# A change to a kernel

A Trainium2 kernel in raw Bass. Each change is traced through the code before it is run; then its result is given, and at the end why.

## The inputs

From the reference program:

~~~python
D_MODEL = 1024
BATCH = 1
SEQ = 256
DEPTH = 2
GRID_W = 64
CTX_LEN = 256
NA_HEADS = 8
NA_HEAD_DIM = 64
NA_WIDTH = NA_HEADS * NA_HEAD_DIM
NA_KR_MAX = 8
NA_KC = 16
SC_WIDTH = D_MODEL - NA_WIDTH
SC_CONV_W = 3
IN_WIDTH = 3 * NA_WIDTH + 3 * SC_WIDTH
CONF_CONV_W = 31
N_EXPERTS = 16
N_GROUPS = 4
EXPERTS_PER_GROUP = N_EXPERTS // N_GROUPS
TOP_K = 2
EXPERT_FF = 512
N_EVEN = (DEPTH + 1) // 2
N_ODD = DEPTH // 2
EPS = 1e-6
kernel_name = "hybrid_natten_shortconv_conformer_grouped_moe_dit"
SPLITS = [NA_WIDTH, 2 * NA_WIDTH, 3 * NA_WIDTH, 3 * NA_WIDTH + SC_WIDTH, 3 * NA_WIDTH + 2 * SC_WIDTH]
_drawn_inputs = setup_inputs
def setup_inputs(seed: int = 0) -> dict:
    key = jax.random.key(seed)
    ks = iter(jax.random.split(key, 32))
    nrm = lambda shape, s: jax.random.normal(next(ks), shape, jnp.float32) * s
    d = D_MODEL
    return {
        "x": nrm((BATCH, SEQ, d), 1.0),
        "c": nrm((BATCH, d), 1.0),
        "ctx": nrm((BATCH, CTX_LEN, d), 1.0),
        "c_ctx": nrm((d,), 1.0),
        "norm1_g": 1.0 + nrm((DEPTH, d), 0.02),
        "norm2_g": 1.0 + nrm((DEPTH, d), 0.02),
        "w_mod": nrm((DEPTH, d, 6 * d), 0.5 * d ** -0.5),
        "b_mod": nrm((DEPTH, 6 * d), 0.02),
        "na_w_in": nrm((N_EVEN, d, IN_WIDTH), d ** -0.5),
        "na_rpb": nrm((N_EVEN, NA_HEADS, 2 * NA_KR_MAX - 1, 2 * NA_KC - 1), 0.02),
        "sc_conv_w": nrm((N_EVEN, SC_CONV_W, SC_WIDTH), SC_CONV_W ** -0.5),
        "ab_w_out": nrm((N_EVEN, d, d), d ** -0.5),
        "cf_pw1_w": nrm((N_ODD, d, 2 * d), d ** -0.5),
        "cf_pw1_b": nrm((N_ODD, 2 * d), 0.02),
        "cf_dw_w": nrm((N_ODD, CONF_CONV_W, d), CONF_CONV_W ** -0.5),
        "cf_dw_b": nrm((N_ODD, d), 0.02),
        "cf_ln_g": 1.0 + nrm((N_ODD, d), 0.02),
        "cf_ln_b": nrm((N_ODD, d), 0.02),
        "cf_pw2_w": nrm((N_ODD, d, d), d ** -0.5),
        "cf_pw2_b": nrm((N_ODD, d), 0.02),
        "router_w": nrm((d, N_EXPERTS), d ** -0.5),
        "router_b": nrm((N_EXPERTS,), 0.01),
        "moe_w1": nrm((DEPTH, N_EXPERTS, d, EXPERT_FF), d ** -0.5),
        "moe_w3": nrm((DEPTH, N_EXPERTS, d, EXPERT_FF), d ** -0.5),
        "moe_w2": nrm((DEPTH, N_EXPERTS, EXPERT_FF, d), EXPERT_FF ** -0.5),
        "final_g": 1.0 + nrm((d,), 0.02),
    }
def setup_inputs(seed=0):
    import zlib
    import numpy as np
    out = dict(_drawn_inputs(seed))
    spreads = {}
    factors = {'na_rpb': 64.0,
     'cf_pw1_b': 5.407,
     'cf_ln_g': 16.992,
     'cf_ln_b': 7.218,
     'cf_pw2_b': 13.894,
     'final_g': 8.093}
    for name, (base, spread) in spreads.items():
        noise = np.random.default_rng([zlib.crc32(name.encode()), seed]).standard_normal(out[name].shape)
        drawn = base * np.exp(spread * noise) if base else spread * noise
        out[name] = __import__('jax').numpy.asarray(drawn.astype(out[name].dtype))
    for name, factor in factors.items():
        out[name] = (out[name] * factor).astype(out[name].dtype)
    return out
~~~

## The kernel

This version passes the check below. Parts that the changes do not touch are left out, as marked.

~~~python
from contextlib import ExitStack
import concourse.bass as bass
from concourse import mybir
F32 = mybir.dt.float32
F32R = mybir.dt.float32r
I32 = mybir.dt.int32
ALU = mybir.AluOpType
ACT = mybir.ActivationFunctionType
AX = mybir.AxisListType
P = 128
D = 1024
KC = D // P
# ... lines 13 to 15 left out
HALF = 512
# ... lines 17 to 23 left out
TAPS = 31
PAD = (TAPS - 1) // 2
EXPERTS = 16
GROUPS = 4
# ... lines 28 to 35 left out
RAW = 8
SPL = 6
# ... lines 38 to 40 left out
W_GROUP = PER_GROUP * W_EXPERT
MODS = 12
QUAD = 32
QW = D // 4
C_ID, C_TRI, C_ROW = 0, P, 2 * P
C_SLOT = C_ROW + TILES * P
# ... lines 47 to 50 left out
C_STACK = C_OFF + PER_GROUP ** 2
C_TOK = C_STACK + QUAD
C_N = C_TOK + NT
# ... lines 54 to 56 left out
SHIFTS = 4
STEPS = (TAPS + SHIFTS - 1) // SHIFTS
REP = SEQ + SHIFTS * (STEPS - 1)
UPAD = SEQ + 32
BA, BB, BC, BY, BT, BX = (0, 2), (1, 3), 3, 4, 6, 7
# ... lines 62 to 68 left out
def first_stream():
    out = []
    def mod(v):
        out.extend(("mod", v, k) for k in range(KC))
# ... lines 73 to 75 left out
    def among(name_cols, mods_, per):
        m = [("mod", v, k) for v in mods_ for k in range(KC)]
# ... lines 78 to 81 left out
        del out[first:]
        for i, u in enumerate(units):
            here = int((i + 1) * per) - int(i * per)
            out.extend(m[:here])
            del m[:here]
            out.append(u)
        out.extend(m)
    mod(0)
    mod(1)
    w("in", NA, NA)
    among([("in", 2 * NA, NA), ("in", 0, NA), ("in", 3 * NA + SC, SC), ("in", 3 * NA + 2 * SC, SC), ("in", 3 * NA, SC)],
# ... lines 93 to 98 stand in the diff
def second_stream():
    pw1, pw2 = [], []
    for c in range(0, D, BLOCK):
        pw1.extend(("w", "pw1", c, h) for h in range(DENSE))
# ... lines 103 to 109 stand in the diff
MOD_AT = [base + i for base, stream in ((0, FIRST), (SECOND_U, SECOND)) for i, u in enumerate(stream) if by_tensor(u)]
def tensor_count(u):
# ... lines 112 to 115 left out
W_FIRST = sum(u[0] == "w" for u in FIRST)
W_SECOND = sum(u[0] == "w" for u in SECOND)
MOE_U = (len(FIRST), SECOND_U + len(SECOND))
MOE_W = (W_FIRST, W_FIRST + GROUPS * W_GROUP + W_SECOND)
SECOND_W = W_FIRST + GROUPS * W_GROUP
SECOND_AT = [SECOND_U + i for i, u in enumerate(SECOND) if not by_tensor(u)]
assert W_GROUP % RAW == 0 and W_GROUP % SPL == 0
PER = {
    "w_rounded": (lambda L: W_GROUP, lambda L: MOE_W[L]),
    "w_used": (lambda L: W_GROUP, lambda L: MOE_W[L]),
    "unit_done": (lambda L: W_GROUP, lambda L: done_count(MOE_U[L] - 1)),
# ... lines 127 to 138 left out
    "x_added": (lambda L: 0, lambda L: 4 * L),
}
# ... lines 141 to 146 stand in the diff
            "xg_rest": 6, "picked": NT * PER_GROUP, "spread_T": 3, "spread_set": 3}
class Turn:
    def __init__(self, L, g, sems, spill=None, spill_raw=None, after=None):
        self.L, self.g, self.sems, self.spill, self.spill_raw, self.after = L, g, sems, spill, spill_raw, after or {}
    def wait(self, eng, name, k):
        if name in self.after:
            eng.wait_ge(self.sems[name], self.after[name] + k)
            return
        per, base = (f(self.L) for f in PER[name])
        if self.spill is None:
            eng.wait_ge(self.sems[name], self.g * per + (base + k))
        elif k <= 0:
            eng.wait_ge(self.sems[name], GROUPS * per + base + k)
        else:
            eng.wait_ge(self.spill[name], k)
    def sem(self, name):
        return (self.sems if self.spill is None else self.spill)[name]
    def loaded(self, eng, j):
        u = MOE_U[self.L] + j
        if self.spill is None:
            eng.wait_ge(self.sems["raw_in"][u % RAW], self.g * (16 * W_GROUP // RAW) + 16 * (u // RAW + 1))
        else:
            eng.wait_ge(self.spill_raw[u % RAW], 16 * (j // RAW + 1))
    def loaded_sem(self, j):
        u = MOE_U[self.L] + j
        return (self.sems["raw_in"] if self.spill is None else self.spill_raw)[u % RAW]
def program(nc, x, c, ctx, c_ctx, norm1_g, norm2_g, w_mod, b_mod, na_w_in, na_rpb, sc_conv_w, ab_w_out,
            cf_pw1_w, cf_pw1_b, cf_dw_w, cf_dw_b, cf_ln_g, cf_ln_b, cf_pw2_w, cf_pw2_b, router_w, router_b,
            moe_w1, moe_w3, moe_w2, final_g, consts, bias_scratch, mod_scratch, tok_scratch0, tok_scratch1, y_scratch0, y_scratch1, out):
    with ExitStack() as stack:
# ... lines 177 to 181 left out
        whi = sb("whi", [P, SPL, UNIT], F32R)
        wlo = sb("wlo", [P, SPL, UNIT], F32R)
        xres = sb("xres", [P, NT, D])
        mods_at = nc.sbuf_base
        mods = sb("mods", [P, 6 * D])
# ... lines 187 to 192 left out
        cst = sb("cst", [P, C_N])
        ones = sb("ones", [P, P])
        cols = sb("cols", [P, R_N])
        wq = sb("wq", [P, D // QUAD, STEPS])
# ... lines 197 to 222 left out
        dwsort = at("dwsort", [STEPS, SHIFTS * D], 8, base=mods_at)
# ... lines 224 to 290 left out
        ps = stack.enter_context(nc.psum_tensor("ps", [P, 8, HALF], F32))
        ident = cst[:, C_ID:C_ID + P]
# ... lines 293 to 306 left out
        mod_row = sem("mod_row")
        mod_out = [sem("mod_out0"), sem("mod_out1")]
# ... lines 309 to 311 left out
        rows_T = sem("rows_T")
# ... lines 313 to 359 left out
        y_clear = sem("y_clear")
# ... lines 361 to 386 left out
        taps_in = sem("taps_in")
# ... lines 388 to 396 left out
        sems = {"w_rounded": w_rounded, "w_used": w_used, "unit_done": unit_done, "xg_rounded": xg_rounded,
# ... lines 398 to 402 left out
        def spill_turn():
            return Turn(0, GROUPS, sems, spill, spill_raw)
        def wide_turn(i):
            return Turn(1, GROUPS - 1 + i, sems, after={n: v + i * ONE_WIDE[n] for n, v in AFTER_LOOP.items()})
# ... lines 407 to 423 left out
        def _(eng):
            def free(u):
                if u >= RAW:
                    last = u - RAW
                    if last in MOD_AT:
                        eng.wait_ge(tensor_unit, tensor_count(last))
                    else:
                        eng.wait_ge(unit_done, done_count(last))
# ... lines 432 to 445 left out
            def load_turn(tn, first):
                for j in range(W_GROUP):
                    slot = (MOE_U[tn.L] + j) % RAW
                    tn.wait(eng, "unit_done", j - RAW + 1)
                    if j < RAW and MOE_U[tn.L] + j - RAW in MOD_AT:
                        eng.wait_ge(tensor_unit, tensor_count(MOE_U[tn.L] + j - RAW))
# ... lines 452 to 462 left out
            def load_experts():
                with eng.Fori(0, GROUPS) as g:
                    load_turn(Turn(0, g, sems), g * PER_GROUP)
            def load_spill():
# ... lines 467 to 473 left out
                with eng.Else():
                    eng.nop()
                eng.end_ifs()
            def load_ordered():
                eng.wait_ge(flag_set, 2)
                for i in range(GROUPS):
                    first = eng.value_load(flag[0:1, 2 + i:3 + i], min_val=0, max_val=EXPERTS - PER_GROUP)
                    load_turn(Turn(1, i, sems) if i < GROUPS - 1 else wide_turn(0), first)
# ... lines 482 to 487 left out
                with eng.Else():
                    eng.nop()
# ... lines 490 to 496 left out
            def replicate(ch):
# ... lines 498 to 500 left out
                for s in range(SHIFTS // 2):
# ... lines 502 to 508 stand in the diff
                replicate(2 * j + 1)
            load_dense(SECOND[cuts[4]:], SECOND_U + cuts[4])
# ... lines 511 to 516 left out
        def _(eng):
# ... lines 518 to 523 left out
            def quads(tile):
                return tile[0:P:QUAD]
            eng.dma_start(quads(bmr[:, 0:4, :]), b_mod[0, 2 * D:6 * D].rearrange("(v q n) -> q v n", v=4, q=4)) \
               .then_inc(mod_bias_in, 16)
            for i, src in enumerate((norm2_g[0:1], norm1_g[1:2], norm2_g[1:2])):
                eng.dma_start(quads(gnr[:, i:i + 1, :]), src.rearrange("v (q n) -> q v n", q=4)).then_inc(mod_bias_in, 16)
            def mod_move(v):
                eng.wait_ge(mod_row, v - 1)
                eng.dma_start(mod_scratch[v].rearrange("(q n) -> q n", q=4),
                              mrow[0:P:QUAD, v % 2, :]).then_inc(mod_out[v % 2], 16)
# ... lines 534 to 549 left out
            eng.dma_start(cst[:, P:], consts[:, P:]).then_inc(small_in, 16)
# ... lines 551 to 556 left out
            for h in range(HEADS):
                eng.wait_ge(bias_in[h], 64)
                full = bias[:, h].rearrange("p t (r c) -> p (t r) c", r=ROWS)
                mask = cst[:, C_MASK:C_MASK + GRID_W].unsqueeze(1).broadcast_to([P, NT * ROWS, GRID_W])
                nc.gpsimd.tensor_tensor(full, full, mask, ALU.add).then_inc(bias_masked, 1)
            for v in range(2, 5):
                mod_move(v)
# ... lines 564 to 566 left out
            mod_move(5)
            eng.dma_start(quads(bmr[:]), b_mod[1].rearrange("(v q n) -> q v n", v=6, q=4)).then_inc(mod_bias_in, 16)
            mod_fill(5, g2keep[:])
            mod_move(6)
            def mod_next(v):
                mod_fill(v, mods[:, (v - 6) * D:(v - 5) * D])
            tok_scratch = (tok_scratch0, tok_scratch1)
# ... lines 574 to 580 stand in the diff
                eng.dma_start(y_scratch[L][0:SEQ].rearrange("(p t) (q n) -> p (t q) n", p=P, q=4),
                              zeros.unsqueeze(1).broadcast_to([P, NT * D // SEQ, SEQ])).then_inc(y_put, 16)
# ... lines 583 to 596 left out
            mod_move(7)
            mod_next(6)
            mod_next(7)
            tokens_out(0)
            taps = dwsort[:].rearrange("j (g s c) -> j s g c", s=SHIFTS, c=QUAD)
            whole = TAPS // SHIFTS * SHIFTS
            by_step = cf_dw_w[0, 0:whole, :].rearrange("(j s) (g c) -> j s g c", s=SHIFTS, c=QUAD)
            by_tap = cf_dw_w[0].rearrange("t (g c) -> t g c", c=QUAD)
            for shift in range(SHIFTS):
                eng.dma_start(taps[0:STEPS - 1, shift], by_step[:, shift]).then_inc(taps_in, 16)
                tap = min(whole + shift, TAPS - 1)
                eng.dma_start(taps[STEPS - 1:STEPS, shift], by_tap[tap:tap + 1]).then_inc(taps_in, 16)
            eng.wait_ge(places_set, 1)
            for tile in range(1, GROUPS):
                if tile > 1:
                    eng.wait_ge(gathered, tile)
                fetch_rows(0, tile)
                if tile > 1:
# ... lines 615 to 623 stand in the diff
                if ch >= 3:
                    eng.wait_ge(diag_used, ch - 2)
                for s in range(SHIFTS // 2, SHIFTS):
                    for g in range(SHIFTS):
                        eng.dma_start(urep[s * QUAD:(s + 1) * QUAD, ch % 3, g, :],
                                      uT[g * QUAD:(g + 1) * QUAD, ch, s:s + REP]).then_inc(rep_soft[ch % 3], 16)
            mod_move(9)
            mod_next(9)
            mod_move(10)
            mod_next(10)
            mod_move(11)
            mod_next(11)
# ... lines 636 to 653 left out
        def _(eng):
            A = nc.scalar
            def round_dense(u, n):
                eng.wait_ge(raw_in[u % RAW], 16 * (u // RAW + 1))
                if n >= SPL:
                    eng.wait_ge(w_used, n - SPL + 1)
                A.copy(whi[:, n % SPL, :], raw[:, u % RAW, :]).then_inc(w_rounded, 1)
            def round_turn(tn, j):
                tn.loaded(eng, j)
                tn.wait(eng, "w_used", j - SPL + 1)
                A.copy(whi[:, (MOE_W[tn.L] + j) % SPL, :], raw[:, (MOE_U[tn.L] + j) % RAW, :]).then_inc(tn.sem("w_rounded"), 1)
            def table(f):
                A.activation(stat[:, 2, 3:4], ones[:, 0:1], f)
            def norm(n, srcs, dsts, ready=lambda i: None):
                for i, (s, d) in enumerate(zip(srcs, dsts)):
# ... lines 669 to 672 left out
            dense_units = [u for u, unit in enumerate(FIRST) if unit[0] == "w"]
            left = list(enumerate(dense_units))
            def round_upto(k):
                while left and left[0][0] < k:
                    n, u = left.pop(0)
                    round_dense(u, n)
            eng.dma_start(early[R_C:R_C + 8, :], c.rearrange("a (k p) -> (a k) p", p=P)).then_inc(early_in, 16)
            eng.dma_start(early[R_CC:R_CC + 8, :], c_ctx.rearrange("(k p) -> k p", p=P)).then_inc(early_in, 16)
            eng.dma_start(ident, consts[:, C_ID:C_ID + P]).then_inc(consts_in, 16)
            eng.dma_start(early[R_G:R_G + 8, :], norm1_g[0].rearrange("(k p) -> k p", p=P)).then_inc(early_in, 16)
            eng.dma_start(early[R_B:R_B + 16, :], b_mod[0, 0:2 * D].rearrange("(k p) -> k p", p=P)).then_inc(early_in, 16)
            eng.wait_ge(rows_T, 1)
# ... lines 685 to 699 left out
            eng.wait_ge(rows_T, 2)
# ... lines 701 to 791 left out
            def experts(L):
# ... lines 793 to 812 left out
                def y_round_halves(tn):
                    for a in range(2):
                        cut = slice(a * HALF, (a + 1) * HALF)
                        tn.wait(eng, "y_scaled", a + 1)
                        A.copy(yhi[:, cut], yg[:, cut]).then_inc(tn.sem("y_rounded"), 1)
# ... lines 818 to 841 left out
                def wide_y_round(tn, e):
# ... lines 843 to 846 left out
                    for a in range(2):
                        cut = slice(a * HALF, (a + 1) * HALF)
                        tn.wait(eng, "y_scaled", e + 1 + a)
                        A.copy(y_hi[e][:, cut], yg[:, cut]).then_inc(tn.sem("y_rounded"), 1)
                def wide(i):
# ... lines 852 to 855 left out
                    for j in range(W_GROUP):
# ... lines 857 to 859 left out
                        if j == 8 and i == 0:
                            y_round(Turn(L, GROUPS - 1, sems))
# ... lines 862 to 874 left out
                start = Turn(L, 0, sems)
# ... lines 876 to 882 left out
                A.copy(posB[:], ps[:, BT, 0:SEQ]).then_inc(route_act, 1)
                with eng.Fori(0, LOOPS[L] - 1) as g:
# ... lines 885 to 891 stand in the diff
                eng.wait_ge(flag_set, 1 + 2 * L)
# ... lines 893 to 898 stand in the diff
                        turn(tn, 0, 0)
                        y_round(tn)
                    else:
# ... lines 902 to 927 stand in the diff
                eng.wait_ge(diag_used, ch + 1)
                bias_of = cols[:, R_DWB + ch:R_DWB + ch + 1]
                A.activation(cT[:, ch, :], ps[:, ch, 0:SEQ], ACT.Identity, bias=bias_of).then_inc(conv_set, 1)
                A.activation(cs[:, ch, 1, :], ps[:, ch, 0:SEQ], ACT.Square, bias=bias_of).then_inc(conv_set, 1)
            for j in range(4):
                for m in range(2):
                    ch = 2 * j + m
                    tile_done(eng, PROJ["pw1"] + 4 * j + 2 + m)
# ... lines 936 to 939 left out
                round_second(4 * (j + 1) + 6)
# ... lines 941 to 943 left out
            round_second(W_SECOND - 2)
# ... lines 945 to 957 left out
            round_second(W_SECOND)
# ... lines 959 to 963 left out
        def _(eng):
# ... lines 965 to 970 left out
            def rest_dense(u, n):
                eng.wait_ge(w_rounded, n + 1)
                V.tensor_tensor(wlo[:, n % SPL, :], raw[:, u % RAW, :], whi[:, n % SPL, :], ALU.subtract).then_inc(unit_done, 1)
            todo = [u for u, unit in enumerate(FIRST) if not by_tensor(unit)]
            nw = [0]
            def upto(k):
                while nw[0] < k:
                    rest_dense(todo.pop(0), nw[0])
# ... lines 979 to 981 left out
            def mod_sum(v):
                bank = mod_bank(v)
                eng.wait_ge(tensor_unit, KC * (v + 1))
                eng.wait_ge(mod_bias_in, 16 * (4 if v < 6 else 5))
                if v >= 4:
                    eng.wait_ge(mod_out[v % 2], 16 * (v // 2 - 1))
                row = mrow[:, v % 2, :]
                sums = V.tensor_tensor(row, ps[:, bank, 0:QW], bmr[:, (v - 2) % 4 if v < 6 else v - 6, :], ALU.add)
                if v in GAINS:
                    link(sums)
                    sums = V.scalar_tensor_tensor(out=row, in0=row, scalar=1.0, in1=gnr[:, GAINS.index(v), :], op0=ALU.add, op1=ALU.mult)
                sums.then_inc(mod_row, 1)
# ... lines 994 to 1094 left out
            for n in range(2, 16):
# ... lines 1096 to 1099 left out
                if n == 2:
                    mod_sum(4)
# ... lines 1102 to 1120 left out
            for n in range(8):
# ... lines 1122 to 1124 left out
                if n == 0:
                    mod_sum(5)
                if n == 5:
                    mod_sum(6)
# ... lines 1129 to 1132 left out
            def wide_pick(i):
                for e in range(PER_GROUP):
                    for t in range(NT):
                        V.tensor_scalar(pick[:, t, (GROUPS - 1 + e) * P:(GROUPS + e) * P], cst[:, C_ROW + 1 + i * P:C_ROW + 1 + (i + 1) * P],
                                        wpos[:, t, e:e + 1], None, ALU.is_equal).then_inc(wide_turn(i).sem("picked"), 1)
            def experts(L):
# ... lines 1139 to 1142 left out
                mod_filled(eng, 6 * L + 3)
                for t in range(NT):
# ... lines 1145 to 1152 stand in the diff
                def grp(i):
                    return rt[:, i].rearrange("p t (g e) -> p t g e", e=PER_GROUP)
# ... lines 1155 to 1166 left out
                off = cst[:, C_OFF:C_OFF + PER_GROUP ** 2].unsqueeze(1).broadcast_to(wide)
                low = cst[:, C_LOW:C_LOW + PER_GROUP ** 2].unsqueeze(1).broadcast_to(wide)
                gsc = rt[:, RANK].rearrange("p t n -> p (t n)")[:, 0:NT * GROUPS].rearrange("p (t g) -> p t g", t=NT)
                prio = cst[:, C_PRIO:C_PRIO + GROUPS].unsqueeze(1).broadcast_to([P, NT, GROUPS])
# ... lines 1171 to 1192 left out
                number = cst[:, C_PRIO:C_PRIO + GROUPS]
# ... lines 1194 to 1214 left out
                for a, b in ((0, 1), (1, slots)):
                    for t in range(NT):
                        V.tensor_scalar(pick[:, t, a * P:b * P], cst[:, C_ROW + a * P:C_ROW + b * P], rt[:, POS, t, 0:1], None,
                                        ALU.is_equal).then_inc(pick_set, 1)
                for t in range(NT):
                    V.tensor_scalar(diag[:, t, :], ident, rt[:, POS, t, 0:1], None, ALU.mult).then_inc(pos_diag, 1)
# ... lines 1221 to 1225 left out
                link(V.tensor_tensor(r(T1), r(GSEL), sco, ALU.mult))
                link(V.tensor_reduce(r(T2, 1), r(T1), AX.X, ALU.add))
# ... lines 1228 to 1233 stand in the diff
                    V.tensor_tensor(wlo[:, n % SPL, :], raw[:, (MOE_U[L] + j) % RAW, :], whi[:, n % SPL, :],
                                    ALU.subtract).then_inc(tn.sem("unit_done"), 1)
# ... lines 1236 to 1242 left out
                def y_halves(tn):
                    tn.wait(eng, "w_used", 0)
                    y_free(tn.g)
                    cuts = [slice(a * HALF, (a + 1) * HALF) for a in range(2)]
                    for a in range(2):
                        V.tensor_tensor(yg[:, cuts[a]], ps[:, BY + a, :], g2[:, cuts[a]], ALU.mult).then_inc(tn.sem("y_scaled"), 1)
                    for a in range(2):
                        tn.wait(eng, "y_rounded", a + 1)
                        V.tensor_tensor(ylo[:, cuts[a]], yg[:, cuts[a]], yhi[:, cuts[a]], ALU.subtract).then_inc(tn.sem("y_rest"), 1)
# ... lines 1252 to 1256 left out
                def y_scale(tn):
# ... lines 1258 to 1260 left out
                    V.tensor_tensor(yg[:].rearrange("p (a n) -> p a n", a=2), ps[:, BY:BY + 2, :],
# ... lines 1262 to 1265 left out
                def x_add(tn, i, bank=BX):
                    t, half = i // 2, i % 2
                    tn.wait(eng, "scattered", i + 1)
                    dst = xres[:, t, half * HALF:(half + 1) * HALF]
                    V.tensor_tensor(dst, dst, ps[:, bank, :], ALU.add).then_inc(tn.sem("x_added"), 1)
# ... lines 1271 to 1363 left out
                def wide(i):
                    tn = wide_turn(i)
                    last = Turn(L, GROUPS - 1, sems)
# ... lines 1367 to 1376 left out
                    for j in range(W_GROUP):
                        if i == 0:
                            if j == XG_AT:
                                xg_remainder(GROUPS - 1)
                            if j == 5:
                                y_scale(last)
                            if j == 9:
                                y_remainder(last)
# ... lines 1385 to 1397 left out
                        if i == 0:
                            for k in range(4):
                                if j == SCATTER[k] + 6:
                                    x_add(last, k)
# ... lines 1402 to 1408 left out
                begin = Turn(L, 0, sems)
# ... lines 1410 to 1422 left out
                if L == 0:
                    link(V.tensor_scalar(rt[:, RR, 0, 0:GROUPS], cnt[:, 2 * GROUPS:3 * GROUPS], P + 0.5, None, ALU.is_gt))
                    link(V.tensor_reduce(rt[:, RR, 1, 0:1], rt[:, RR, 0, 0:GROUPS], AX.X, ALU.add))
                    link(V.tensor_tensor(rt[:, RR, 0, 4:8], rt[:, RR, 0, 0:GROUPS], cst[:, C_PRIO:C_PRIO + GROUPS], ALU.mult))
                    link(V.tensor_reduce(rt[:, RR, 1, 1:2], rt[:, RR, 0, 4:8], AX.X, ALU.add))
# ... lines 1428 to 1434 stand in the diff
                turn(Turn(L, LOOPS[L] - 1, sems), ahead=0, prepare=L == 1)
                if L == 1:
# ... lines 1437 to 1442 stand in the diff
                eng.wait_ge(flag_set, 1 + 2 * L)
                over = eng.value_load(flag[0:1, 0:1], min_val=0, max_val=1)
                with eng.If(over > 0):
                  if L == 1:
# ... lines 1447 to 1452 stand in the diff
                    spill_remainder(tn)
                    turn(tn, 0, 0)
                    y_scale(tn)
                    y_remainder(tn)
# ... lines 1457 to 1467 stand in the diff
                    rest_dense(u, n)
# ... lines 1469 to 1475 left out
            mod_filled(eng, 6)
# ... lines 1477 to 1483 stand in the diff
                    hi = fThi[:, 4 * a:4 * a + 4, t * P:(t + 1) * P]
                    lo = fTlo[:, 4 * a:4 * a + 4, t * P:(t + 1) * P]
                    V.tensor_tensor(lo, ps[:, 2 * t + a, :].rearrange("p (k n) -> p k n", k=4), hi, ALU.subtract).then_inc(hT_rest, 1)
# ... lines 1487 to 1493 stand in the diff
                if ch >= 2:
                    eng.wait_ge(diag_used, ch - 1)
                full = [P, SHIFTS, STEPS, QUAD]
                one = cst[:, C_STACK:C_STACK + QUAD].unsqueeze(1).unsqueeze(1).broadcast_to(full)
                V.tensor_tensor(dg[:, ch % 2], one, wq[:, SHIFTS * ch:SHIFTS * (ch + 1), :].unsqueeze(3).broadcast_to(full), ALU.mult) \
                 .then_inc(diag_set, 1)
            for j in range(4):
# ... lines 1501 to 1506 left out
                rest_second(4 * (j + 1) + 6 if j < 3 else W_SECOND - 2)
# ... lines 1508 to 1528 left out
            mod_sum(9)
            eng.wait_ge(pw2b_in, 16)
            mod_filled(eng, 8)
            for n in range(8):
                if n == 2:
                    rest_second(W_SECOND)
                mix(n, PROJ["pw2"], mods[:, 2 * D:3 * D], ytmp2, pbB)
                if n == 1:
                    mod_sum(10)
# ... lines 1538 to 1550 left out
        def _(eng):
# ... lines 1552 to 1565 left out
            def mods_before(u, most=None):
                while mod_units and mod_units[0][0] < u and most != 0:
                    v, k = mod_units[0][1:]
                    if k == 0 and v >= 4:
                        eng.wait_ge(mod_row, v - 3)
                    mod_unit(mod_bank(v))
                    if most is not None:
                        most -= 1
            eng.wait_ge(consts_in, 16)
            eng.wait_ge(early_in, 16 * 4)
            T.transpose(ps[:, 4, 0:R_EARLY], early[:], cst[0:R_EARLY, C_ID:C_ID + R_EARLY]).then_inc(rows_T, 1)
# ... lines 1577 to 1584 left out
            T.transpose(ps[:, 5, 0:R_N - R_EARLY], stage[:], cst[0:R_N - R_EARLY, C_ID:C_ID + R_N - R_EARLY]).then_inc(rows_T, 1)
# ... lines 1586 to 1617 left out
            def finish(ins, last):
                ins.then_inc(w_used if last else proj, 1)
# ... lines 1620 to 1719 left out
            mods_before(FIRST.index(("mod", 5, 0)))
            out_unit = nw[0]
            def out_part(i, ks, first, last):
                have(out_unit + 1)
                dst = ps[:, OUT_BANKS[i], 0:BLOCK]
                for k in ks:
# ... lines 1726 to 1728 left out
                    i3 = T.matmul(dst, catLo[:, k, rows], wpart(out_unit, k, 0, 0, BLOCK), start=False, stop=(last and k == ks[-1]))
                return i3
            for n in range(16 + 1):
                if n + 2 < 16:
                    score(n + 2)
                if n < 16:
# ... lines 1735 to 1743 left out
                    for q in range(4):
                        ins = T.transpose(ps[:, n % 2, q * P:(q + 1) * P], prob[:, n % 2, q * P:(q + 1) * P], ident)
                    ins.then_inc(prob_T, 1)
                if n < 16:
                    mods_before(FIRST.index(("mod", 7, 0)), 1)
# ... lines 1749 to 1765 left out
                        eng.wait_ge(x_mixed, x0 + n - base - 3)
                return free
# ... lines 1768 to 1776 stand in the diff
                T.matmul(ps[:, bank, c + n:c + 2 * n], ones[:], one[:, 0, :], start=False, stop=True)
# ... lines 1778 to 1784 stand in the diff
                        for k in range(4):
                            ins = T.transpose(ps[:, 2 * t + a, k * P:(k + 1) * P],
                                              htok[:, t, (4 * a + k) * P:(4 * a + k + 1) * P], ident)
                        ins.then_inc(h_T, 1)
                eng.wait_ge(small_in, 48)
                eng.wait_ge(mod_row, 5)
                for t in range(NT):
                    eng.wait_ge(hT_rounded, 8 * L + 2 * t + 2)
                    for k in range(KC):
# ... lines 1794 to 1804 stand in the diff
                        for t in range(NT):
                            sel = pick[:, t, bass.ds(tile * P, P)] if not isinstance(tile, int) else pick[:, t, tile * P:(tile + 1) * P]
# ... lines 1807 to 1819 left out
                token_number = lambda t: cst[:, C_TOK + t:C_TOK + t + 1]
# ... lines 1821 to 1825 left out
                def rows_turned(b):
                    for k in range(KC):
                        ins = T.transpose(ps[:, b + k // 4, (k % 4) * P:(k % 4 + 1) * P], xrow[:, k * P:(k + 1) * P], ident)
# ... lines 1829 to 1848 left out
                def wide_spread(tn, a):
                    for e in (2 * a, 2 * a + 1):
                        for t in range(NT):
                            ins = T.transpose(ps[:, BX, (e % 2) * SEQ + t * P:(e % 2) * SEQ + (t + 1) * P], of(t, e), ident)
                    ins.then_inc(tn.sem("spread_T"), 1)
                def scatter(tn, i, bank=None, halves=False):
# ... lines 1855 to 1871 left out
                def turn(tn, prepare=False, ahead=True):
                    looped = tn.spill is None
                    for j in range(W_GROUP):
# ... lines 1875 to 1901 left out
                        else:
                            bank = (BA if name == "w1" else BB)[e % 2]
# ... lines 1904 to 1933 left out
                def wide(i):
                    tn = wide_turn(i)
                    last = Turn(L, GROUPS - 1, sems)
# ... lines 1937 to 1942 left out
                    for j in range(W_GROUP):
# ... lines 1944 to 1946 left out
                        if i == 0:
                            if j == SCATTER[0]:
                                tn.wait(eng, "spread_set", 1)
                            for k in range(4):
                                if j == SCATTER[k]:
                                    scatter(last, k)
                        if j == WIDE_SPREAD[0]:
                            if i == 0:
                                last.wait(eng, "x_added", 4)
# ... lines 1956 to 1970 left out
                        if name == "w2":
# ... lines 1972 to 1975 left out
                            for half in range(2):
                                cut = slice(half * HALF, (half + 1) * HALF)
                                ins = three(ps[:, WIDE_BY[e] + half, :], hidThi[:, q, :], hidTlo[:, q, :],
                                            moe_slot(whi, n)[:, cut], moe_slot(wlo, n)[:, cut], q == 0, q == 3)
                        else:
                            if name == "w1" and q == 0 and (e or i):
                                tn.wait(eng, "xg_rest", 2 * (e + i))
                            bank = (BA if name == "w1" else BB)[e % 2]
                            for k in range(2):
                                cut = slice(k * FF, (k + 1) * FF)
                                ins = three(ps[:, bank, :], (xghi, xg2hi)[e % 2][:, 2 * q + k, :], (xglo, xg2lo)[e % 2][:, 2 * q + k, :],
# ... lines 1987 to 1991 left out
                with eng.Fori(0, LOOPS[L] - 1) as g:
                    turn(Turn(L, g, sems))
                if L == 1:
                    turn(Turn(L, LOOPS[L] - 1, sems), prepare=True)
                    wide(0)
# ... lines 1997 to 2002 stand in the diff
                over = eng.value_load(flag[0:1, 0:1], min_val=0, max_val=1)
                with eng.If(over > 0):
# ... lines 2005 to 2010 stand in the diff
                    turn(tn)
                    eng.wait_ge(spread_set, 1)
# ... lines 2013 to 2033 stand in the diff
            def conv(ch):
                for copied in (rep_in, rep_soft):
                    eng.wait_ge(copied[ch % 3], 16 * SHIFTS ** 2 // 2 * (ch // 3 + 1))
                eng.wait_ge(diag_set, ch + 1)
                for j in range(STEPS):
                    for g in range(SHIFTS):
                        ins = T.matmul(ps[g * QUAD:(g + 1) * QUAD, ch, 0:SEQ], dg[:, ch % 2, g, j, :],
                                       urep[:, ch % 3, g, SHIFTS * j:SHIFTS * j + SEQ], start=(j == 0), stop=(j == STEPS - 1))
# ... lines 2042 to 2047 left out
            done_n = SECOND_W
            for j in range(4):
                if j == 2:
                    eng.wait_ge(mod_row, 7)
                    eng.wait_ge(cols_set, 4)
                for part_i in range(2):
                    for m in range(2):
                        dst = ps[:, 2 * j + m, part_i * SEQ:(part_i + 1) * SEQ]
                        for k in range(KC):
                            if m == 0 and k % 4 == 0:
                                if j == 0 and part_i == 0:
                                    eng.wait_ge(hT_rest, 3 + k // 4)
                                eng.wait_ge(unit_done, done_count(SECOND_AT[done_n - SECOND_W + k // 4]))
# ... lines 2061 to 2080 left out
            mods_before(SECOND_U + SECOND.index(("mod", 10, 4)))
            npj = 0
            for b in range(4):
                eng.wait_ge(unit_done, done_count(SECOND_AT[done_n - SECOND_W + 1]))
# ... lines 2085 to 2142 left out
def shape_constants():
# ... lines 2144 to 2156 left out
    k[:, C_STACK:C_STACK + QUAD] = np.tile(np.eye(QUAD), (P // QUAD, 1))
# ... lines 2158 to 2174 left out
    for L in range(2):
        args.append(nc.dram_tensor(f"tok_scratch{L}", [SEQ + 1, D], F32, kind="Internal").ap())
    for L in range(2):
# ... lines 2178 to 2182 left out
~~~

## The check

Each version is built for the chip and then run in the instruction-level simulator with its race detector on. The run must end, and the outputs must be finite and agree with the reference within bounds. A version can fail by a data race, a semaphore race, a deadlock, NaN or inf, wrong values, a read of memory that it has not written, or a refusal by the build. The simulator fills memory that was never written with NaN and refuses most reads of bytes that still belong to an earlier tile.

## Change 1, to the kernel above

~~~diff
--- before.py
+++ after.py
@@ -93,6 +93,7 @@
           range(2, 5), 1)
     among([("out", 0, D)], (5, 6), 2)
     mod(7)
+    mod(8)
     return out
 def by_tensor(unit):
     return unit[0] == "mod"
@@ -103,7 +104,7 @@
         pw1.extend(("w", "pw1", D + c, h) for h in range(DENSE))
         pw2.extend(("w", "pw2", c, h) for h in range(DENSE))
     mod = lambda v: [("mod", v, k) for k in range(KC)]
-    return mod(8) + pw1 + pw2[:SPL] + mod(9) + mod(10) + pw2[SPL:] + mod(11)
+    return pw1 + pw2[:SPL] + mod(9) + mod(10) + pw2[SPL:] + mod(11)
 FIRST = first_stream()
 SECOND = second_stream()
 SECOND_U = len(FIRST) + GROUPS * W_GROUP
@@ -141,6 +142,7 @@
 SPILL_SEMS = ("gathered", "xg_rounded", "xg_rest", "w_rounded", "w_used", "unit_done", "silu_set", "hid_set", "hid_T", "hidT_rounded", "hidT_rest",
               "y_scaled", "y_rounded", "y_rest", "scattered", "x_added")
 HEAD = 2
+AHEAD = 4
 AFTER_LOOP = {"y_scaled": 10, "y_rounded": 3, "y_rest": 3, "scattered": 8, "x_added": 8, "gathered": 8, "xg_rounded": 16,
               "xg_rest": 16, "picked": 0, "spread_T": 0, "spread_set": 0}
 ONE_WIDE = {"y_scaled": 5, "y_rounded": 5, "y_rest": 5, "scattered": 4, "x_added": 4, "gathered": 3, "xg_rounded": 6,
@@ -502,7 +504,7 @@
                     for g in range(SHIFTS):
                         eng.dma_start(urep[s * QUAD:(s + 1) * QUAD, ch % 3, g, :],
                                       uT[g * QUAD:(g + 1) * QUAD, ch, s:s + REP]).then_inc(rep_in[ch % 3], 16)
-            cuts = [0, 22, 26, 30, 34]
+            cuts = [0, 14, 18, 22, 26]
             for j in range(4):
                 load_dense(SECOND[cuts[j]:cuts[j + 1]], SECOND_U + cuts[j])
                 replicate(2 * j)
@@ -574,7 +576,7 @@
             def tokens_out(L):
                 eng.wait_ge(h_set, 4 * L + 2)
                 eng.dma_start(tok_scratch[L][0:SEQ].rearrange("(t p) d -> p t d", p=P), htok[:]).then_inc(tok_out[L], 16)
-                eng.wait_ge(y_clear, 2 * L + 1)
+                eng.wait_ge(y_clear, L + 1)
                 zeros = spread[:].bitcast(F32)
                 eng.dma_start(tok_scratch[L][SEQ].rearrange("(q n) -> q n", q=4), zeros[0:4, :]).then_inc(y_put, 16)
                 eng.wait_ge(y_put, 80 * L + 16)
@@ -615,9 +617,10 @@
                     put_rows(0, tile - 2)
             put_rows(0, GROUPS - 2)
             rows_back(0)
+            mod_move(8)
             eng.wait_ge(h_T, 13)
             eng.dma_start(pbB[:], cf_pw2_b[0].partition_broadcast(P)).then_inc(pw2b_in, 16)
-            mod_move(8)
+            eng.wait_ge(rows_T, 3)
             mod_next(8)
             for ch in range(KC):
                 eng.wait_ge(gate_set, ch + 1)
@@ -885,7 +888,7 @@
                     turn(Turn(L, g, sems))
                 turn(Turn(L, LOOPS[L] - 1, sems), ahead=0)
                 if L == 0:
-                    y_round_halves(Turn(L, GROUPS, sems))
+                    last = Turn(L, GROUPS, sems)
                 else:
                     xg_round(LOOPS[L])
                     wide(0)
@@ -893,6 +896,7 @@
                 over = eng.value_load(flag[0:1, 0:1], min_val=0, max_val=1)
                 with eng.If(over > 0):
                     if L == 0:
+                        y_round_halves(last)
                         tn = spill_turn()
                         tn.wait(eng, "gathered", 1)
                         xg_copy(tn.sem("xg_rounded"))
@@ -902,26 +906,34 @@
                         tn = wide_turn(1)
                         wide(1)
                     tn.wait(eng, "x_added", 4)
+                    if L == 0:
+                        round_ahead()
                 with eng.Else():
-                    eng.nop()
+                    if L == 0:
+                        round_ahead()
+                        y_round_halves(last)
+                    else:
+                        eng.nop()
                 eng.end_ifs()
+            second = [(u, SECOND_W + i) for i, u in enumerate(SECOND_AT)]
+            def round_ahead():
+                for u, n in second[:AHEAD]:
+                    round_dense(u, n)
             experts(0)
-            second = [(u, SECOND_W + i) for i, u in enumerate(SECOND_AT)]
+            del second[:AHEAD]
             def round_second(k):
                 while second and second[0][1] - SECOND_W < k:
                     u, n = second.pop(0)
                     round_dense(u, n)
             table(ACT.Sqrt)
             norm(4, [xres[:, 0], xres[:, 1]], [junk[:, 0], junk[:, 1]], lambda t: eng.wait_ge(x_added, 2 + 2 * t))
-            round_second(2)
+            round_second(6)
             for t in range(NT):
                 for a in range(2):
                     n = 12 + 2 * t + a
                     eng.wait_ge(h_T, n + 1)
                     A.copy(fThi[:, 4 * a:4 * a + 4, t * P:(t + 1) * P],
                            ps[:, 2 * t + a, :].rearrange("p (k n) -> p k n", k=4)).then_inc(hT_rounded, 1)
-                round_second(3 + t)
-            round_second(6)
             eng.wait_ge(rows_T, 3)
             A.copy(wq[:].rearrange("p k t -> p (k t)"), ps[:, 5, 0:D // QUAD * STEPS]).then_inc(cols_set, 1)
             def conv_out(ch):
@@ -1145,8 +1157,6 @@
                     modulated(htok, t, mods[:, 3 * D:4 * D])
                 V.memset(spread[:].bitcast(F32), 0.0).then_inc(y_clear, 1)
                 mod_sum((7, 11)[L])
-                eng.wait_ge(mod_row, (6, 10)[L])
-                V.memset(ps[:, BY:BY + 2, :], 0.0).then_inc(y_clear, 1)
                 (SCO, SEL, PAIR, GRP, EQ, W4, ONE, RANK, T1, GSEL, GATE, POS, RR, T2) = range(14)
                 def r(i, n=EXPERTS):
                     return rt[:, i, :, 0:n]
@@ -1228,6 +1238,8 @@
                 link(V.reciprocal(r(EQ, 1), r(T2, 1)))
                 V.tensor_tensor(r(GATE), r(T1), r(EQ, 1).broadcast_to([P, NT, EXPERTS]), ALU.mult).then_inc(routed, 1)
                 eng.wait_ge(routed, 2 * L + 2)
+                if L == 0:
+                    mod_sum(8)
                 def rest_turn(tn, j):
                     n = MOE_W[L] + j
                     tn.wait(eng, "w_rounded", j + 1)
@@ -1428,7 +1440,6 @@
                     link(V.tensor_scalar(rt[:, RR, 1, 2:3], rt[:, RR, 1, 0:1], float(GROUPS), None, ALU.mult))
                     link(V.tensor_tensor(rt[:, RR, 1, 1:2], rt[:, RR, 1, 2:3], rt[:, RR, 1, 1:2], ALU.subtract))
                     V.tensor_copy(flag[:, 0:2], rt[:, RR, 1, 0:2]).then_inc(flag_set, 1)
-                eng.wait_ge(y_clear, 2 * L + 2)
                 eng.wait_ge(route_act, 2 * L + 2)
                 with eng.Fori(0, LOOPS[L] - 1) as g:
                     turn(Turn(L, g, sems))
@@ -1437,6 +1448,7 @@
                     wide(0)
                 else:
                     last = Turn(L, GROUPS, sems)
+                def last_added():
                     y_halves(last)
                     for i in range(4):
                         x_add(last, i, LAST_BANKS[i])
@@ -1447,6 +1459,7 @@
                     wide(1)
                     wide_turn(1).wait(eng, "x_added", 4)
                   else:
+                    last_added()
                     tn = spill_turn()
                     last.wait(eng, "x_added", 4)
                     set_spread(cst[:, C_SLOT + GROUPS:C_SLOT + GROUPS + 1]).then_inc(spread_set, 1)
@@ -1457,11 +1470,20 @@
                     for i in range(4):
                         x_add(tn, i, LAST_BANKS[i])
                     tn.wait(eng, "x_added", 4)
+                    rest_ahead()
                 with eng.Else():
+                  if L == 0:
+                    rest_ahead()
+                    last_added()
+                  else:
                     eng.nop()
                 eng.end_ifs()
+            second = [(u, SECOND_W + i) for i, u in enumerate(SECOND_AT)]
+            def rest_ahead():
+                for u, n in second[:AHEAD]:
+                    rest_dense(u, n)
             experts(0)
-            second = [(u, SECOND_W + i) for i, u in enumerate(SECOND_AT)]
+            del second[:AHEAD]
             def rest_second(k):
                 while second and second[0][1] - SECOND_W < k:
                     u, n = second.pop(0)
@@ -1477,7 +1499,6 @@
             for t in range(NT):
                 modulated(fh, t, mods[:, 0:D])
             for t in range(NT):
-                rest_second(t + 1)
                 for a in range(2):
                     n = 12 + 2 * t + a
                     eng.wait_ge(hT_rounded, n - 8 + 1)
@@ -1487,7 +1508,6 @@
             rest_second(6)
             link(V.memset(uT[:, :, 0:PAD], 0.0))
             link(V.memset(uT[:, :, PAD + SEQ:], 0.0))
-            mod_sum(8)
             eng.wait_ge(cols_set, 4)
             link(V.memset(wq[P - QUAD:P, :, STEPS - 1:STEPS], 0.0))
             def stack(ch):
@@ -1768,9 +1788,9 @@
             for i in range(3):
                 block_right(lambda k, part, t: (catHi, catLo)[part][:, k, t * P:(t + 1) * P], range(NT), four,
                             after_mix(PROJ["out"], 0))
-            def idle_products(n):
+            def idle_products(n, bank=2):
                 for _ in range(n):
-                    T.matmul(ps[:, 2, :], ident, cst[:, C_ROW:C_ROW + HALF], start=True, stop=True)
+                    T.matmul(ps[:, bank, :], ident, cst[:, C_ROW:C_ROW + HALF], start=True, stop=True)
             def counts(bank, c, tri, one):
                 n = one.shape[-1]
                 T.matmul(ps[:, bank, c:c + 2 * n].rearrange("p (t n) -> p t n", t=2), tri, one, start=True, stop=False)
@@ -1778,7 +1798,7 @@
                 T.matmul(ps[:, bank, c + 2 * n:c + 3 * n], ones[:], one[:, 0, :], start=True, stop=False)
                 return T.matmul(ps[:, bank, c + 2 * n:c + 3 * n], ones[:], one[:, 1, :], start=False, stop=True)
             def experts(L):
-                mods_before(MOE_U[L])
+                mods_before(MOE_U[L] - (KC, 0)[L])
                 for t in range(NT):
                     eng.wait_ge(h_set, 4 * L + t + 1)
                     for a in range(2):
@@ -1794,11 +1814,17 @@
                         ins = T.matmul(ps[:, BX, t * EXPERTS:(t + 1) * EXPERTS], hTr[:, k, t * P:(t + 1) * P], rw[:, k, :],
                                        start=(k == 0), stop=(k == KC - 1))
                 ins.then_inc(route_pe, 1)
-                idle_products(2)
+                if L:
+                    idle_products(2)
+                else:
+                    mods_before(MOE_U[L], 4)
                 eng.wait_ge(routed, 2 * L + 1)
                 tri = cst[:, C_TRI:C_TRI + P]
                 counts(BC, 64, tri, rt[:, 6, :, 0:GROUPS]).then_inc(route_pe, 1)
-                idle_products(2 + L)
+                if L:
+                    idle_products(3)
+                else:
+                    mods_before(MOE_U[L], 4)
                 def gather(tile, done=gathered):
                     for k in range(KC):
                         dst = ps[:, k // 4, (k % 4) * P:(k % 4 + 1) * P]
@@ -1997,6 +2023,7 @@
                 else:
                     turn(Turn(L, LOOPS[L] - 1, sems), ahead=False)
                     last = Turn(L, GROUPS, sems)
+                def last_scattered():
                     for i in range(4):
                         scatter(last, i, LAST_BANKS[i], halves=True)
                 eng.wait_ge(flag_set, 1 + 2 * L)
@@ -2005,6 +2032,7 @@
                   if L == 1:
                     wide(1)
                   else:
+                    last_scattered()
                     tn = spill_turn()
                     gather(GROUPS, tn.sem("gathered"))
                     tn.wait(eng, "xg_rest", 2)
@@ -2013,21 +2041,23 @@
                     for i in range(4):
                         scatter(tn, i, LAST_BANKS[i])
                 with eng.Else():
+                  if L == 0:
+                    last_scattered()
+                  else:
                     eng.nop()
                 eng.end_ifs()
             experts(0)
-            mods_before(SECOND_U + SECOND.index(("mod", 9, 0)), 6)
-            eng.wait_ge(taps_in, 16 * 2 * SHIFTS)
-            for g in range(D // QUAD):
-                ins = T.transpose(ps[:, 5, g * STEPS:(g + 1) * STEPS], dwsort[:, g * P:(g + 1) * P], cst[0:STEPS, C_ID:C_ID + STEPS])
-            ins.then_inc(rows_T, 1)
+            idle_products(4, 5)
             for t in range(NT):
                 eng.wait_ge(h_set, 2 + t + 1)
                 for a in range(2):
                     for k in range(4):
                         ins = T.transpose(ps[:, 2 * t + a, k * P:(k + 1) * P], fh[:, t, (4 * a + k) * P:(4 * a + k + 1) * P], ident)
                     ins.then_inc(h_T, 1)
-                mods_before(SECOND_U + SECOND.index(("mod", 9, 0)), 2)
+            eng.wait_ge(taps_in, 16 * 2 * SHIFTS)
+            for g in range(D // QUAD):
+                ins = T.transpose(ps[:, 5, g * STEPS:(g + 1) * STEPS], dwsort[:, g * P:(g + 1) * P], cst[0:STEPS, C_ID:C_ID + STEPS])
+            ins.then_inc(rows_T, 1)
             def wpart2(n0, k, part, c0, width):
                 tile = (whi, wlo)[part]
                 return dense(tile, n0 + k // 4)[:, k % 4, c0:c0 + width]
~~~

### Trace

1. Hunks in order.
 - Streams: `mod(8)` moves from the head of `SECOND` to the end of `FIRST`. `len(FIRST)`, `MOE_U[0]` and `SECOND_U` grow by 8; `MOE_U[1]` is unchanged.
 - `AHEAD = 4`; sync `cuts` fall by 8.
 - gpsimd: the `y_clear` wait becomes `L + 1`; `mod_move(8)` moves earlier; `rows_T` 3 precedes `mod_next(8)`.
 - Scalar: `y_round_halves` goes into the branches; four dense units are rounded by `round_ahead`; `round_second` is regrouped.
 - Vector: the memset of `ps[:, BY:BY + 2, :]` and both its waits go; `mod_sum(8)` moves into routing; `last_added` and `rest_ahead` go into the branches.
 - Tensor: `idle_products` takes a bank; mod 8 runs as 4 + 4 units inside layer 0 routing; `last_scattered` goes into the branches; the tap transposes into bank 5 move behind the h transposes; four idle products go to bank 5.

2. Raw ring. The shift of 8 equals `RAW`, so slot residues hold. The first eight expert units now follow mod 8 units. `if j < RAW and MOE_U[tn.L] + j - RAW in MOD_AT` waits for `tensor_count` of exactly those units. `MOD_AT` is built from the new streams. Mod 7 stood in that place before; the form is the same, and units per stream total are unchanged. Weight counts such as `W_FIRST` and `SECOND_W` do not move.

3. Mod 8 order on the tensor queue. `mods_before(MOE_U[0] - 8)` stops after mod 7. Then `most=4` runs k=0..3 and again k=4..7. At k=0 it waits `mod_row` >= 5, which is mod 6 summed (`mod_row` reaches v-1 after mod v). Could it deadlock with `mod_sum(8)`? That waits `tensor_unit` 72, `mod_bias_in` 80 and `mod_out[0]` 48. The second four units follow `counts`, which needs `routed` 1, issued before the vector queue waits for `routed` 2 and reaches `mod_sum(8)`. Moves 2, 4 and 6 give 48 and stand before `tokens_out(0)`. No cycle appears.

4. `mrow` reuse. `mod_sum(8)` writes row 0 after move 6 has finished. `mod_move(8)` waits `mod_row` 7. `mod_sum(10)` waits `mod_out[0]` >= 64, so move 8 precedes it. This orders both directions.

5. `y_clear`. One increment per layer remains, on the `spread` memset: values 1 and 2. gpsimd waits 1 and 2. The other printed wait, `2 * L + 2`, is deleted. No printed wait asks for more.

6. The removed clear of BY, banks 4 and 5. Is anything read there before the first w2? `AFTER_LOOP["y_scaled"]` is 10: two from layer 0 `y_halves`, one from `y_scale(last)` in layer 1, and seven from turns (four in layer 0, three in layer 1). So each loop turn holds one `y_scale`, and turn 0 scales a group -1 from `ps[:, BY:BY + 2, :]`, all 1024 columns. Does a result use it? `put_rows(0, ...)` runs for tiles 0, 1, 2, and group 3 goes through `last_added`, so the garbage scale feeds no printed store. What remains is whether every column was written. In layer 1, pw1 writes `ps[:, 2 * j + m, ...]` over both halves of all eight banks. In layer 0, the printed writers of banks 4 and 5 are transposes of a few columns; mod products, if they lie there, are read over `0:QW`, 256 columns. The projections, the scores and the attention banks are left out. The point stays open and carries the largest risk: an unwritten column would be a read of unwritten PSUM.

7. Bank ownership of mod 8. `mod_bank` is left out. The old clear waited for `mod_row` 6 before writing BY, which suggests that mods sit in banks 4 and 5. If so, BX, BC, BT and banks 0 to 3, which routing and gather use, are disjoint from mod 8. The first w2 into BY needs hidden values made with later vector work, after `mod_sum(8)` in that in-order queue.

8. Weights rounded ahead, Else path. Scalar rounds n = SECOND_W..SECOND_W+3, waiting `w_used` >= SECOND_W-5 up to SECOND_W-2. The tensor turn brings it to SECOND_W. Raw units SECOND_U..+3 need only expert `unit_done` from the last turn. Vector `rest_ahead` waits `w_rounded` n+1, then `last_added` scales; scalar then runs `y_round_halves` on `y_scaled`. The orders match on both queues: ahead work first, then y. The tensor queue enters `last_scattered` without needing the dense units. No circular wait.

9. If path. All three engines do the last group first, then the spill. Both ahead calls follow `tn.wait(eng, "x_added", 4)`, so the spill's use of `whi`, `wlo` and raw has ended. Spill counts go to `spill` semaphores, so the absolute counts still fit. `second` and the two helpers are defined before `experts(0)`; `del second[:AHEAD]` then drops the four units, and layer 1 never calls them.

10. Later dense units. `round_second(6)` adds n up to SECOND_W+5, waiting `w_used` SECOND_W, already met. Vector `rest_second(6)` finishes units 4 and 5. Sync's first slice of 14 needs, for unit 13, the remainder of unit 5. Reachable.

11. Bank 5 after layer 0. Do idle products race a read of BY? Vector's `y_halves` makes both reads of BY before its first `y_rest`. The scatter's waits are left out, but its matrices need `yhi` and `ylo`, and ending the scatter implies those exist. `LAST_BANKS` is left out; the old transposes into bank 5 stood behind `taps_in` and some mods, neither of which waits for `x_add`, which makes bank 5 unlikely to be among them. `bank=2` as default keeps the other calls. The operands `ident` and `cst` have been used throughout.

12. `dwsort` shares the base `mods_at`. With its offset it can reach `mods[:, 2 * D:3 * D]`, which `mod_next(8)` writes. Moving mod 8 earlier removes the old order, and `eng.wait_ge(rows_T, 3)` restores it: the transposes have read the taps. Tensor reaches them after `h_set` 4 and `taps_in`; gpsimd issued the taps long before. Scalar takes `rows_T` 3 after its h copies, in the tensor order, and vector then gets `cols_set` 4.

13. Weighing. Waits and counts close everywhere they are printed. The riskiest new access is turn 0's `y_scale` of uncleared banks 4 and 5 in layer 0; no printed line proves it written, nor shows it unwritten, and its values reach no printed store. The `mods` overlap closes on `rows_T` 3. The forecast is a pass, with an unwritten PSUM read as the main alternative.

Verdict before the run: it passes the check (chance of passing: 66 in 100).

### Result

The version passed the check. It also gave the right result on a Trainium2 chip.

## Why change 1 passed

A near version failed with a data race:

~~~text
RaceCondition: Single-core race (core 0)
READ(dwsort_60) without proper synchronization with prior op WRITE(mods) that updates mod_in0 to 32, but this READ only waited on mod_in0 >= 16. The prior op is SDMA packets on SWDGE queue 0 (qPoolDynamic) engines 0,1,2,3,4,5,6,7,8,9,10,11,12,13,14,15 (#80 on engine 0).
Prior Instruction I-2029 :  PL DMACopy wait:S[mod_out0]>=64 out=[dt.float32@mods_set+2048:[[6144, 128], [1, 1024]]] in=[dt.float32@mod_scratch_set+8192:[[0, 128], [1, 1024]]] queue=qPoolDynamic mode=Copy oob_is_err=True cce_op=AluOpType.bypass single_packet=False ant_dge_precooked=False  update:S[mod_in0]+=16
[cut]
~~~

From that version to this one:

~~~diff
--- before.py
+++ after.py
@@ -619,7 +619,8 @@
             rows_back(0)
             mod_move(8)
-            mod_next(8)
             eng.wait_ge(h_T, 13)
             eng.dma_start(pbB[:], cf_pw2_b[0].partition_broadcast(P)).then_inc(pw2b_in, 16)
+            eng.wait_ge(rows_T, 3)
+            mod_next(8)
             for ch in range(KC):
                 eng.wait_ge(gate_set, ch + 1)
~~~

The easiest break was in bytes shared under two names. `dwsort` is built with `base=mods_at`, and `mod_next(8)` writes `mods[:, 2 * D:3 * D]`. At least two facts of the code used to hold that write back. The tap transposes stood on the tensor queue before the h transposes, so gpsimd's `eng.wait_ge(h_T, 13)` came after them. `mod_sum(8)` also ran on the vector queue only after `hT_rounded`, hence after `h_T`. The change moves the transposes behind the h transposes and `mod_sum(8)` into routing, so neither covers the write. The added `eng.wait_ge(rows_T, 3)` does: the third `rows_T` increment is put on the last tap transpose.

The near version has `mod_next(8)` straight after `mod_move(8)`, before any such wait. Its message prints I-2029, a write at `mods_set+2048` (2 * D), 1024 wide, from `mod_scratch_set+8192` (8 * D), which is mod 8. It races a READ of `dwsort_60` that, as the message puts it, only waited on `mod_in0 >= 16`, while the write updates `mod_in0` to 32. The reader's instruction is cut; it is likely a tap transpose. The rule, that a write on one queue over bytes still to be read on another needs a wait that covers the reader, comes from the message and the code. Keeping `mod_next(8)` after `h_T` 13 but without `rows_T` 3 is not run.

The trace in hindsight. The forecast was right. Step 12 decided it, naming the shared base and `rows_T` 3. Its "Moving mod 8 earlier removes the old order" is false as the whole cause: `mod_next(8)` still follows `h_T` 13 here, and that order was lost because the tap transposes moved behind the h transposes.

Step 13 ranked turn 0's `y_scale` of uncleared banks 4 and 5 as riskiest; the near run shows the `mods` overlap as a place that did break. The pass settles step 6's doubt for the simulator: no read of unwritten PSUM was refused. The right chip result is separate evidence.

Steps 7 and 11 rested on the left-out `mod_bank` and `LAST_BANKS`, and step 6 on left-out writers of banks 4 and 5. Step 2's "units per stream total are unchanged" holds only for the two streams together: `FIRST` gains eight units and `SECOND` loses eight. The other printed counts, recomputed, hold.

To carry over. When reads of a tile that aliases another are moved later on their queue, check every write to the shared bytes for a wait that still covers those reads; a counter that used to be incremented after them may now rise before them.
